# A change to a kernel

A Trainium2 kernel in Tile for eight cores. Each change is traced through the code before it is run; then its result is given, and at the end why.

## The inputs

From the reference program:

~~~python
D_MODEL = 2048
BATCH = 1
SEQ = 256
DEPTH = 2
GRID_W = 64
CTX_LEN = 256
HEAD_DIM = 128
BLOCK = 128
ROPE_THETA = 10000.0
EPS = 1e-6
NEG_INF = -1e30
A_HEADS = 8
A_KV_HEADS = 2
A_GROUP = A_HEADS // A_KV_HEADS
WINDOW = 128
A_WIDTH = A_HEADS * HEAD_DIM
A_KV = A_KV_HEADS * HEAD_DIM
B_WIDTH = 1024
HYENA_ORDER = 2
HYENA_BANDS = 16
HYENA_EMB = 1 + 2 * HYENA_BANDS
HYENA_HID = 64
SHORT_CONV = 3
DECAY_TARGET = 1e-2
DECAY_MAX = abs(math.log(DECAY_TARGET)) / 0.3
DECAY_MIN = abs(math.log(DECAY_TARGET)) / 1.5
C_HEADS = 8
C_KV_HEADS = 2
C_GROUP = C_HEADS // C_KV_HEADS
C_WIDTH = C_HEADS * HEAD_DIM
C_KV = C_KV_HEADS * HEAD_DIM
M_HEADS = 8
Q_LORA = 512
KV_LORA = 256
NOPE_DIM = 128
ROPE_DIM = 64
V_DIM = 128
QK_DIM = NOPE_DIM + ROPE_DIM
M_WIDTH = M_HEADS * V_DIM
BRANCH = A_WIDTH + B_WIDTH
EVEN_SPLIT = (A_WIDTH, A_KV, A_KV, 3 * B_WIDTH, BRANCH)
ODD_SPLIT = (C_WIDTH, C_KV, C_KV, Q_LORA, KV_LORA, ROPE_DIM, BRANCH)
EVEN_IN = sum(EVEN_SPLIT)
~~~

The reference program's inputs, by name, type and shape, before any split over the cores:

~~~text
x: bfloat16 [1, 256, 2048]
c: bfloat16 [1, 2048]
ctx: bfloat16 [1, 256, 2048]
c_ctx: bfloat16 [2048]
ada_w: bfloat16 [2, 2048, 6144]
ada_b: bfloat16 [2, 6144]
norm_g: bfloat16 [2, 2048]
w_out: bfloat16 [2, 2048, 2048]
ev_w_in: bfloat16 [1, 2048, 6656]
ev_qn_g: bfloat16 [1, 128]
ev_kn_g: bfloat16 [1, 128]
ev_sink: bfloat16 [1, 8]
ev_conv_w: bfloat16 [1, 3, 3072]
ev_conv_b: bfloat16 [1, 3072]
hy_w1: bfloat16 [1, 33, 64]
hy_b1: bfloat16 [1, 64]
hy_f1: bfloat16 [1, 64]
hy_w2: bfloat16 [1, 64, 64]
hy_b2: bfloat16 [1, 64]
hy_f2: bfloat16 [1, 64]
hy_w3: bfloat16 [1, 64, 4096]
hy_bias: bfloat16 [1, 2, 1024]
od_w_in: bfloat16 [1, 2048, 4416]
od_qn_g: bfloat16 [1, 128]
od_kn_g: bfloat16 [1, 128]
od_cq_g: bfloat16 [1, 512]
od_ckv_g: bfloat16 [1, 256]
od_wuq: bfloat16 [1, 512, 1536]
od_wukv: bfloat16 [1, 256, 2048]
od_mq_g: bfloat16 [1, 192]
od_mk_g: bfloat16 [1, 192]
~~~

## The kernel

This version passes the check below. Parts that the changes do not touch are left out, as marked.

~~~python
import math
import numpy as np
import ml_dtypes
import concourse.bass as bass
from concourse import mybir
BF = mybir.dt.bfloat16
F32 = mybir.dt.float32
FR = mybir.dt.float32r
ALU = mybir.AluOpType
ACT = mybir.ActivationFunctionType
AX = mybir.AxisListType
CB = ("core_a", "core_b", "hbm")
G8 = [list(range(8))]
EPS = 1e-6
L = 256
def input_shard_spec():
    return {
        "w_out": (None, None, CB),
        "od_wuq": (None, None, CB),
        "od_wukv": (None, None, CB),
        "ev_sink": (None, CB),
    }
def _tables():
    t = {}
    def rope(n_rot):
        pos = np.arange(L)
        row, col = (pos // 64).astype(np.float32), (pos % 64).astype(np.float32)
        nf = n_rot // 4
        inv = (10000.0 ** (-np.arange(nf, dtype=np.float32) / nf)).astype(np.float32)
        ang = np.concatenate([row[:, None] * inv, col[:, None] * inv], -1).astype(np.float32)
        c, s = np.cos(ang).T, np.sin(ang).T
        return np.stack([np.concatenate([c, c], 0), np.concatenate([s, s], 0)], 1).astype(np.float32)
    t["rope128"] = rope(128)
    t["rope64"] = rope(64)
    rx = np.zeros((128, 2, 512), np.float32)
    rx[:, :, 0:256] = t["rope128"]
    rx[:, 0, 256:512] = 1.0
    t["rope128x"] = rx
    def perm(n):
        h = n // 2
        p = np.zeros((n, n), np.float32)
        for d in range(h):
            p[d, d + h] = -1.0
            p[d + h, d] = 1.0
        return p.T.copy()
    t["perm128"] = perm(128)
    t["perm64"] = perm(64)
    n = 2 * L
    tt, ff = np.arange(L)[:, None].astype(np.float64), np.arange(L)[None, :].astype(np.float64)
    ang = 2 * np.pi * ((tt * ff) % n) / n
    fc, fs = np.cos(ang), -np.sin(ang)
    fs[:, 0] = np.cos(np.pi * np.arange(L))
    f = np.concatenate([fc, fs], 1)
    t["dft"] = np.ascontiguousarray(f.reshape(2, 128, 512).transpose(1, 0, 2)).astype(np.float32)
    ic = np.cos(ang).T * 2 / n
    ic[0] /= 2
    isn = -np.sin(ang).T * 2 / n
    isn[0] = np.cos(np.pi * np.arange(L)) / n
    i = np.concatenate([ic, isn], 0)
    t["idft"] = np.ascontiguousarray(i.reshape(4, 128, 256).transpose(1, 0, 2)).astype(np.float32)
    tp = (np.arange(L, dtype=np.float32) / np.float32(L - 1)).astype(np.float32)
# ... lines 62 to 70 left out
    m = np.where(np.abs(q[:, None] - q[None, :]) <= 128, 0.0, -1e30)
    t["mask"] = np.ascontiguousarray(m.reshape(2, 128, 256).transpose(1, 0, 2)).astype(ml_dtypes.bfloat16)
    t["ident"] = np.eye(128, dtype=np.float32)
    return t
def kernel(tc, ins, outs):
    nc = tc.nc
    V, S, P, T, DQ = nc.vector, nc.scalar, nc.gpsimd, nc.tensor, nc.sync
    pid = nc.partition_id()
    tabs = {k: nc.inline_tensor(v, name="tab_" + k) for k, v in _tables().items()}
    ds = bass.ds
    import contextlib
    es = contextlib.ExitStack()
    with es:
        cp = es.enter_context(tc.sbuf_pool(name="cp", bufs=1))
        wp = es.enter_context(tc.sbuf_pool(name="wp", bufs=1))
        phase = [None, None]
        def next_phase(name):
            if phase[0] is not None:
                phase[0].__exit__(None, None, None)
            phase[0] = tc.sbuf_pool(name=name, bufs=1, reuse_waits="tile") if name else None
            if name:
                phase[1] = phase[0].__enter__()
# ... lines 93 to 96 left out
        def acc(shape=(128, 512), dt=F32):
            return accp.tile(list(shape), dt, name="acc", tag="acc")
        def misc(shape=(128, 512), dt=F32):
            return mp.tile(list(shape), dt, name="misc", tag="misc")
        def mm(out, lhsT, rhs, start, stop):
            T.matmul(out, lhsT, rhs, start=start, stop=stop)
        def warm(n):
            pw = misc()
            for i in range(n):
                mm(pw[:], wo0[0][:, 0, 0:128], wo0[0][:, 0:2, :].rearrange("p a n -> p (a n)"), True, True)
        def tmp(shape, dt, tag, bufs=None):
            return phase[1].tile(list(shape), dt, name=tag, tag=tag, bufs=bufs)
        I32 = mybir.dt.int32
        def weave(*gs):
            gs = list(gs)
            while gs:
                for g in list(gs):
                    if next(g, gs) is gs:
                        gs.remove(g)
# ... lines 116 to 130 left out
        def rsqrt(*a, **k):
            weave(rsqrt_g(*a, **k))
        def gathers(items):
            with tc.collective(replica_groups=G8, shared_outs=[d for d, _ in items], sems=len(items)) as cc:
                for i, (d, s) in enumerate(items):
                    cc.remote_dma_broadcast_einops(d, s, remote_sem=cc.sems[i], repeat="R p f -> S p R f")
                for i, (d, s) in enumerate(items):
                    cc.wait_inc(cc.sems[i], 16, acquire=[d])
        EN = mybir.EngineType
        man = tc.manual_schedule(engines={EN.SP, EN.PE, EN.DVE, EN.Activation})
        man.__enter__()
        kvh = pid // 4
        tb = pid % 4
        def after(dst, src):
            DQ.dma_start(out=dst[0:1, 0, 0:2], in_=src[0:1, 0, 0:2])
        hv = cp.tile([4, 64], BF, name="hv")
# ... lines 147 to 155 left out
        for s, nm in enumerate(("x", "ctx")):
            DQ.dma_start(out=xo[:, 2 * s:2 * s + 2, :], in_=ins[nm][0].rearrange("(a p) n -> p a n", p=128)[:, :, ds(pid * 256, 256)])
        ident = cp.tile([128, 128], F32, name="ident")
        DQ.dma_start(out=ident[:], in_=tabs["ident"][:, :])
        adaw = {}
        def load_ada(l, part, hold=False):
            w = wp.tile([128, 16, 256], BF, name=f"ada{l}{part}", tag="ada", bufs=2)
            if hold:
                V.tensor_copy(w[0:1, 0, 0:4], ss[0:1, :])
            DQ.dma_start(out=w[:], in_=ins["ada_w"][l].rearrange("(k p) n -> p k n", p=128)[:, :, ds(pid * 256 + part * 2048, 256)])
            adaw[l, part] = w
        vb = cp.tile([32, 128], BF, name="vb")
        V.memset(vb[:], 0.0)
        ones_m = cp.tile([128, 128], F32, name="ones_m")
        V.memset(ones_m[:], 1.0)
        ones128 = cp.tile([128, 128], FR, name="ones128")
        V.tensor_scalar(ones128[:], ones_m[:], 1.0 / 128, None, op0=ALU.mult)
        ones1 = cp.tile([128, 128], FR, name="ones1")
        V.tensor_copy(ones1[:], ones_m[:])
        onesb = cp.tile([128, 128], BF, name="onesb")
        V.memset(onesb[:], 1.0)
        ss = cp.tile([128, 4], F32, name="ss")
# ... lines 178 to 180 left out
        identb = cp.tile([128, 128], BF, name="identb")
        crow = cp.tile([32, 128], BF, name="crow")
        P.dma_start(out=crow[0:16, :], in_=ins["c"][0].rearrange("(k p) -> k p", p=128))
        P.dma_start(out=crow[16:32, :], in_=ins["c_ctx"][:].rearrange("(k p) -> k p", p=128))
        va = cp.tile([8, 256], BF, name="va")
        P.dma_start(out=va[0:6, :], in_=ins["ada_b"].rearrange("l (t n) -> (l t) n", t=3)[:, ds(pid * 256, 256)])
        P.dma_start(out=va[6:8, :], in_=ins["norm_g"][:, ds(pid * 256, 256)])
        load_ada(0, 1)
        rows = {}
        def vrow(name, src, n, w=128):
            r = sum(x[1] for x in rows.values())
            rows[name] = (r, n)
            DQ.dma_start(out=vb[r:r + n, 0:w], in_=src)
        wev = ins["ev_w_in"][0].rearrange("(k p) n -> p k n", p=128)
        W0 = {}
        def w4(name, shape=(128, 16, 128)):
            return wp.tile(list(shape), BF, name=name, tag="w4", bufs=6)
        def load_w0(name, off, hold=None):
            w = w4("w0" + name)
            if hold is not None:
                after(w, hold)
            DQ.dma_start(out=w[:], in_=wev[:, :, ds(off, 128)])
            W0[name] = w
        HYO = 1536
        load_ada(0, 0, hold=True)
        vrow("cw", ins["ev_conv_w"].rearrange("o t (s n) -> (o t s) n", s=3)[:, ds(pid * 128, 128)], 9)
        vrow("cb", ins["ev_conv_b"].rearrange("o (s n) -> (o s) n", s=3)[:, ds(pid * 128, 128)], 3)
        vrow("hb", ins["hy_bias"][0][:, ds(pid * 128, 128)], 2)
        vrow("eq", ins["ev_qn_g"][:, :], 1)
        vrow("ek", ins["ev_kn_g"][:, :], 1)
        load_w0("z", pid * 128 + HYO + 2048)
        load_w0("x1", pid * 128 + HYO)
        hw3 = tmp((64, 4, 128), BF, "hw3")
        dec = tmp((128, 2, 128), F32, "dec")
# ... lines 215 to 222 left out
        U0 = {(c, hl): wp.tile([128, 8, 512], BF, name=f"U0{c}{hl}", tag="u0" + "abcd"[2 * c + hl]) for c in range(2) for hl in range(2)}
        wod = ins["od_w_in"][0].rearrange("(k p) n -> p k n", p=128)
        w1a = [wp.tile([128, 4, 1024], BF, name=f"w1a{i}") for i in range(2)]
        def load_w1a(i):
            if i > 1:
                w1a.append(wp.tile([128, 4, 1024], BF, name=f"w1a{i}", tag=f"ob{i - 2}"))
            DQ.dma_start(out=w1a[i][:], in_=wod[:, 4 * i:4 * i + 4, 1024:2048])
        def w0tail():
            W0["x2"] = w4("w0x2")
            V.tensor_copy(hw3[0:1, 0, 0:2], us[1, 0][0:1, 0:2])
            V.tensor_copy(W0["x2"][0:1, 0, 0:2], us[1, 1][0:1, 0:2])
            DQ.dma_start(out=hw3[:], in_=ins["hy_w3"][0].rearrange("h (o n) -> h o n", o=4)[:, :, ds(pid * 128, 128)])
            DQ.dma_start(out=dec[:], in_=tabs["decay"][:, :, ds(pid * 128, 128)])
            DQ.dma_start(out=W0["x2"][:], in_=wev[:, :, ds(pid * 128 + HYO + 1024, 128)])
            DQ.dma_start(out=dft[:].bitcast(F32), in_=tabs["dft"][:, :, :])
            DQ.dma_start(out=idft[:].bitcast(F32), in_=tabs["idft"][:, :, :])
            load_w0("gb", pid * 128 + 5632)
            load_w0("k", kvh * 128 + 1024)
            load_w0("v", kvh * 128 + 1280)
            load_w0("q", pid * 128)
            DQ.dma_start(out=r128x[:], in_=tabs["rope128x"][:, :, ds(tb * 128, 128)])
            DQ.dma_start(out=perm[:], in_=tabs["perm128"][:, :])
            DQ.dma_start(out=r128[:], in_=tabs["rope128"][:, :, :])
            DQ.dma_start(out=sink[:], in_=ins["ev_sink"][:, :].to_broadcast([128, 1]))
            DQ.dma_start(out=mask[:], in_=tabs["mask"][:, :, :])
            load_w0("ga", pid * 128 + 4608)
            load_ada(0, 2)
            load_ada(1, 1)
            for i in (1, 0):
                if i == 0:
# ... lines 253 to 255 left out
                    DQ.dma_start(out=perm64[:], in_=tabs["perm64"][:, :])
                    DQ.dma_start(out=r128o[:], in_=tabs["rope128"][:, :, ds(pid * 32, 32)])
                    DQ.dma_start(out=r64o[:], in_=tabs["rope64"][:, :, ds(pid * 32, 32)])
                    DQ.dma_start(out=r64[:], in_=tabs["rope64"][:, :, :])
                R["wo0"].insert(0, w4(f"wo0{i}", (128, 8, 256)))
                DQ.dma_start(out=R["wo0"][0][:], in_=ins["w_out"][0].rearrange("(k p) n -> p k n", p=128)[:, 8 * i:8 * i + 8, :])
            R["w1q"] = w4("w1q")
            DQ.dma_start(out=R["w1q"][:], in_=wod[:, :, ds(pid * 128, 128)])
        R = {"wo0": []}
        w1r = wp.tile([128, 16, 320], BF, name="w1r", tag="w1r")
        wuq = wp.tile([128, 4, 192], BF, name="wuq")
        wukv = wp.tile([128, 2, 256], BF, name="wukv")
        perm64 = cp.tile([64, 64], F32, name="perm64")
        r128o = cp.tile([128, 2, 32], F32, name="r128o")
        r64o = cp.tile([64, 2, 32], F32, name="r64o")
        r64 = cp.tile([64, 2, 256], F32, name="r64")
        dft = wp.tile([128, 2, 512], FR, name="dft", tag="dft")
        idft = wp.tile([128, 4, 256], FR, name="idft", tag="idft")
        r128x = cp.tile([128, 2, 128], F32, name="r128x")
        perm = cp.tile([128, 128], F32, name="perm")
        r128 = cp.tile([128, 2, 256], F32, name="r128")
        sink = cp.tile([128, 1], BF, name="sink")
        mask = cp.tile([128, 2, 256], BF, name="mask")
        def stat_gather(ssl, name):
            SG = cp.tile([128, 8, 4], F32, name="SG" + name)
            gathers([(SG[:], ssl)])
            tot = cp.tile([128, 4], F32, name="tot" + name)
            V.tensor_reduce(tot[:], SG[:].rearrange("p r i -> p i r"), axis=AX.X, op=ALU.add)
            r = cp.tile([128, 4], F32, name="rst" + name)
            rsqrt(r[:], tot[:], 1.0 / 2048, 4)
            return r
        def rows_bc(r, n=4, out=None):
            pb = out if out is not None else misc((128, 512))
            for i in range(n):
                dh = tmp((128, 128), BF, "rdh", 4)
                S.activation(dh[:], identb[:], ACT.Copy, scale=r[:, i:i + 1])
                dl = tmp((128, 128), BF, "rdl", 4)
                V.scalar_tensor_tensor(dl[:], identb[:], r[:, i:i + 1], dh[:], op0=ALU.mult, op1=ALU.subtract)
                mm(pb[:, i * 128:(i + 1) * 128], onesb[:], dh[:], True, False)
                mm(pb[:, i * 128:(i + 1) * 128], onesb[:], dl[:], False, True)
            return pb
# ... lines 297 to 301 left out
        scb = cp.tile([128, 2, 2, 16], BF, name="scb")
        V.tensor_copy(scb[:, 0].rearrange("p s k -> p (s k)"), cs[:])
        V.tensor_tensor(scb[:, 1].rearrange("p s k -> p (s k)"), cs[:], scb[:, 0].rearrange("p s k -> p (s k)"), op=ALU.subtract)
        xown = cp.tile([128, 2, 512], BF, name="xown")
# ... lines 306 to 321 left out
        def ada(l, part):
            ada_post(l, part, ada_mm(l, part))
        def ada_mm(l, part, pa=None):
            pa = misc((128, 2, 2, 2)) if pa is None else pa
            for c in range(2):
                for k in range(16):
                    mm(pa[:, c], adaw[l, part][:, k, c * 128:(c + 1) * 128], scb[:, :, :, k], k == 0, k == 15)
            return pa
        def ada_post(l, part, pa):
            s = tmp((128, 2, 2), F32, "adas", 2)
            r = cp.tile([128, 2, 2], F32, name=f"adar{l}{part}")
            V.tensor_copy(s[:], pa[:, :, 1, :])
            for c in range(2):
                V.scalar_tensor_tensor(r[:, c, :], pa[:, c, 0, :], vaT[:, c, 3 * l + part:3 * l + part + 1], s[:, c, :], op0=ALU.add, op1=ALU.add)
            if part == 1:
                for c in range(2):
                    V.tensor_scalar(r[:, c, :], r[:, c, :], 1.0, vaT[:, c, 6 + l:7 + l], op0=ALU.add, op1=ALU.mult)
            adar[l, part] = r
        TWO_PI = 2 * math.pi
# ... lines 341 to 343 left out
        MAGIC = 12582912.0
        def sin_layer(ps, bi, fi):
            a = tmp((64, 256), F32, "sina")
            V.tensor_scalar(a[:], ps, hvT[:, bi:bi + 1], hvT[:, fi:fi + 1], op0=ALU.add, op1=ALU.mult)
            n = tmp((64, 256), F32, "sinn")
            V.tensor_scalar(n[:], a[:], 1.0 / TWO_PI, MAGIC, op0=ALU.mult, op1=ALU.add)
            V.tensor_scalar(n[:], n[:], MAGIC, None, op0=ALU.subtract)
            for cc_ in (C1, C2, C3):
                V.scalar_tensor_tensor(a[:], n[:], -cc_, a[:], op0=ALU.mult, op1=ALU.add)
            V.tensor_scalar(a[:], a[:], 3.1415925, -3.1415925, op0=ALU.min, op1=ALU.max)
            h = tmp((64, 256), F32, "sinh", 2)
            S.activation(h[:], a[:], ACT.Sin)
            return h
        SG = cp.tile([128, 8, 4], F32, name="SG0")
        gathers([(SG[:], ss[:])])
        vaT = cp.tile([128, 2, 8], F32, name="vaT")
        hvT = cp.tile([64, 4], F32, name="hvT")
        hw1f = tmp((33, 64), F32, "hw1f")
        hw2f = tmp((64, 64), F32, "hw2f")
        def warm0(n):
            pw = misc()
            for _ in range(n):
                mm(pw[:], xo[:, 0, 0:128], xo[:, 0:2, :].rearrange("p a n -> p (a n)"), True, True)
        xa = tmp((128, 2, 512), F32, "xa")
        tot = cp.tile([128, 4], F32, name="tot0")
        rst = cp.tile([128, 4], F32, name="rst0")
        def fill_x():
            yield
            yield
            yield V.tensor_copy(hw1f[:], hw1[:])
            yield V.tensor_copy(hvT[:], phv)
            yield V.tensor_copy(hw2f[:], hw2[:])
            yield V.tensor_copy(vaT[:], pva)
            yield ada_post(0, 1, pa01)
# ... lines 378 to 407 left out
        for c in range(2):
# ... lines 409 to 413 left out
            for s in range(2):
                sl = slice(s * 256, s * 256 + 256)
                V.scalar_tensor_tensor(us[c, 1][:, sl], xa[:, c, sl], adar[0, 0][:, c, s:s + 1], us[c, 0][:, sl], op0=ALU.add, op1=ALU.subtract)
        gathers([(U0[c, hl][:], us[c, hl][:]) for c in range(2) for hl in range(2)])
        w0tail()
        h1 = sin_layer(p1[:], 0, 1)
        wo0, w1q = R["wo0"], R["w1q"]
        def utile():
            return [up.tile([128, 2, 2, 128], F32, name=f"u{i}", tag=f"u{i}") for i in range(2)]
        PIECES = [(c, hl) for c in range(2) for hl in range(2)]
        def piece(ps, nm, pi, last=3, first=0, r0=0, r1=8):
            c, hl = PIECES[pi]
            for R in range(r0, r1):
                mm(ps[:], W0[nm][:, 2 * R + c, :], U0[c, hl][:, R, :], pi == first and R == 0, pi == last and R == 7)
        warm0(12)
        pz, px1, px2, pgb = acc(), acc(), acc(), acc()
# ... lines 430 to 466 left out
        vbT = cp.tile([128, 32], F32, name="vbT")
        V.tensor_copy(vbT[:], pvb[:])
        def vec(name, i=0, n=128):
            c = rows[name][0] + i
            return vbT[0:n, c:c + 1]
        def conv3(ps, si, o=None):
            taps = [vec("cw", 3 * j + si) for j in range(3)]
            o = o if o is not None else tmp((128, 2, 256), F32, f"cv{si}")
            pv = ps[:].rearrange("p (s t) -> p s t", s=2)
            S.activation(o[:], pv, ACT.Identity, scale=taps[1], bias=vec("cb", si))
            V.scalar_tensor_tensor(o[:, :, 1:256], pv[:, :, 0:255], taps[0], o[:, :, 1:256], op0=ALU.mult, op1=ALU.add)
            V.scalar_tensor_tensor(o[:, :, 0:255], pv[:, :, 1:256], taps[2], o[:, :, 0:255], op0=ALU.mult, op1=ALU.add)
            return o
        z = conv3(pz, 2, wp.tile([128, 2, 256], F32, name="cvz", tag="oa"))
# ... lines 481 to 488 left out
        KA = cp.tile([128, 2, 2, 128], F32, name="KA")
        KB = cp.tile([128, 2, 2, 128], F32, name="KB")
        KD = cp.tile([128, 2, 2, 128], F32, name="KD")
# ... lines 492 to 498 left out
        def lc_tr(zt):
            pzt = misc((128, 2, 2, 128))
            for c in range(2):
                for s in range(2):
                    T.transpose(pzt[:, c, s, :], zt[:, s, c * 128:(c + 1) * 128], ident[:])
            zT = tmp((128, 2, 256), FR, "zT")
            S.copy(zT[:], pzt[:].rearrange("p c s n -> p c (s n)"))
            return zT
        def lc_dft(zT, order):
# ... lines 508 to 511 left out
            Y = tmp((128, 4, 2, 128), FR, "Y")
# ... lines 513 to 524 left out
        def lc_inv(Y, zt, order, xm, zname):
            py = misc((128, 2, 256))
            for s in range(2):
                for fc in range(4):
                    mm(py[:, s], Y[:, fc, s, :], idft[:, fc, :], fc == 0, fc == 3)
            zn = tmp((128, 2, 256), F32, zname)
            V.scalar_tensor_tensor(zn[:], zt[:], vec("hb", order), py[:], op0=ALU.mult, op1=ALU.add)
            V.tensor_tensor(zn[:], zn[:], xm, op=ALU.mult)
            return zn
        def tokss(ps, n, d, r_name, its=2):
            sq = tmp((128, 512), FR, "sq")
            S.activation(sq[0:d, 0:n], ps, ACT.Square)
            pss = misc((128, 4, 2))
            for i in range(n // 128):
                mm(pss[:, i, :], sq[0:d, i * 128:(i + 1) * 128], ones1[0:d, 0:2], True, True)
            r = tmp((128, 4), F32, r_name)
            rsqrt(r[:, 0:n // 128], pss[:, 0:n // 128, 0], 1.0 / d, n // 128, its=its)
            return r
        def gained(ps, g, n, d=128):
            o = tmp((128, 512), F32, "hq", 2)
            S.activation(o[0:d, 0:n], ps, ACT.Copy, scale=g)
            return o
        def headnorm(ps, g, n, d=128):
            r = tokss(ps, n, d, "hnr")
            o = gained(ps, g, n, d)
            pb = rows_bc(r, n // 128)
            V.tensor_tensor(o[0:d, 0:n], o[0:d, 0:n], pb[0:d, 0:n], op=ALU.mult)
            return o
        def rope(o, n, tab, pm, d=128):
            pr = misc((128, 512))
            mm(pr[0:d, 0:n], pm, o[0:d, 0:n], True, True)
            m = tmp((128, 256), F32, "ropem")
            V.tensor_tensor(m[0:d, 0:n], pr[0:d, 0:n], tab[:, 1, :], op=ALU.mult)
            m2 = tmp((128, 256), F32, "ropem2")
            V.tensor_tensor(m2[0:d, 0:n], o[0:d, 0:n], tab[:, 0, :], op=ALU.mult)
            V.tensor_tensor(o[0:d, 0:n], m2[0:d, 0:n], m[0:d, 0:n], op=ALU.add)
        def split(dst, src):
            S.copy(dst[0], src)
            V.tensor_tensor(dst[1], src, dst[0], op=ALU.subtract)
        def gate(ps, n=512, tag="gate"):
            th = tmp((128, n), F32, "gth")
            S.activation(th[:, 0:n], ps, ACT.Tanh, scale=0.5)
            g = tmp((128, n), F32, tag)
            V.scalar_tensor_tensor(g[:, 0:n], th[:, 0:n], 1.0, ps, op0=ALU.add, op1=ALU.mult)
            return g
# ... lines 570 to 573 left out
        Y = lc_dft(zT, 0)
# ... lines 575 to 581 left out
        Y = lc_dft(zT, 1)
# ... lines 583 to 602 left out
        OB = [wp.tile([128, 8, 512], BF, name=f"OB{i}", tag=f"ob{i}") for i in range(2)]
        KVG0 = wp.tile([128, 8, 384], BF, name="KVG0", tag="oa")
        gsets = [(OB[0][:], obhl[0][:]), (OB[1][:], obhl[1][:]), (KVG0[:], kvs[:])]
        cctx = tc.collective(replica_groups=G8, shared_outs=[d for d, _ in gsets], sems=3)
        cc = cctx.__enter__()
        for i in range(2):
            cc.remote_dma_broadcast_einops(gsets[i][0], gsets[i][1], remote_sem=cc.sems[i], repeat="R p f -> S p R f")
        pssk = misc((128, 2))
        mm(pssk[:], sqk[:], ones1[:, 0:2], True, True)
# ... lines 612 to 621 left out
        split((kvs[:, 0:128], kvs[:, 128:256]), kn[:, 0:128])
        cc.remote_dma_broadcast_einops(gsets[2][0], gsets[2][1], remote_sem=cc.sems[2], repeat="R p f -> S p R f")
        for i in range(3):
            cc.wait_inc(cc.sems[i], 16, acquire=[gsets[i][0]])
        cctx.__exit__(None, None, None)
        V.tensor_copy(w1a[0][0:1, 0, 0:2], kvs[0:1, 128:130])
# ... lines 628 to 636 left out
        for c in range(2):
            DQ.dma_start(out=ada12[c][:], in_=ins["ada_w"][1].rearrange("(k p) n -> p k n", p=128)[:, :, ds(pid * 256 + 4096 + c * 128, 128)])
        qsc = cp.tile([128, 4], F32, name="qsc")
        V.tensor_scalar(qsc[:, 0:1], vec("eq"), 128 ** -0.5, None, op0=ALU.mult)
# ... lines 641 to 643 left out
        nsk = cp.tile([128, 2], F32, name="nsk")
# ... lines 645 to 650 left out
        def pga0(r0, r1):
            for R in range(r0, r1):
                mm(pga[:], W0["ga"][:, 2 * R, :], U0[0, 0][:, R, :], R == 0, False)
# ... lines 654 to 669 left out
        PASS = ((0, 0), (0, 1), (1, 0))
        def sm_max(ps, nk, nr, snk=None):
            m = tmp((128, 1), F32, "sm_m", 4)
            V.tensor_reduce(m[:], ps[:, 0:nk], axis=AX.X, op=ALU.max)
            nm = tmp((128, 1), F32, "sm_nm", 4)
            if snk is not None:
                V.tensor_scalar(nm[:], m[:], nr, snk[:, 1:2], op0=ALU.mult, op1=ALU.min)
            else:
                V.tensor_scalar(nm[:], m[:], nr, None, op0=ALU.mult)
            return nm
        def sm_exp(ps, nk, nm, r, snk=None):
            e = tmp((128, 512), BF, "sm_e", 3)
            zs = tmp((128, 2), F32, "sm_z", 4)
            S.activation(e[:, 0:nk], ps[:, 0:nk], ACT.Exp, bias=nm[:], scale=r, accum_out=zs[:, 0:1])
            if snk is not None:
                S.activation(zs[:, 1:2], snk[:, 0:1], ACT.Exp, bias=nm[:])
            return e, zs
        def sm_diag(zs, snk=None):
            if snk is not None:
                V.tensor_tensor(zs[:, 0:1], zs[:, 0:1], zs[:, 1:2], op=ALU.add)
            rz = tmp((128, 1), F32, "sm_rz", 4)
            V.reciprocal(rz[:], zs[:, 0:1])
            dg = tmp((128, 128), BF, "sm_dg", 4)
            V.tensor_scalar(dg[:], identb[:], rz[:], 0.5, op0=ALU.mult, op1=ALU.mult)
            return dg
        def softmax(ps, nk, nr, r, snk=None):
            e, zs = sm_exp(ps, nk, sm_max(ps, nk, nr, snk), r, snk)
            return e, sm_diag(zs, snk)
        def av(e, dg, nk, oT, q0, vch):
            pp = misc((128, 512))
            n = nk // 128
            for c in range(n):
                mm(pp[:, c * 128:(c + 1) * 128], e[:, c * 128:(c + 1) * 128], dg[:], True, True)
            pT = tmp((128, 512), BF, "sm_pT", 2)
            V.tensor_copy(pT[:, 0:nk], pp[:, 0:nk])
            for c in range(n):
                mm(oT[:, q0:q0 + 128], vch(c), pT[:, c * 128:(c + 1) * 128], c == 0, c == n - 1)
        nrq0 = tmp((128, 4), F32, "nrq0")
        V.tensor_scalar(nrq0[:], rq0[:, 0:4], -1.0, None, op0=ALU.mult)
        def score0(qt):
            lat = qt < 2
            nk, k0 = (512, 0) if lat else (256, 256)
            ps = up.tile([128, 512], F32, name="ps", tag=f"u{qt % 2}") if qt != 2 else acc()
            for n_, (a, b) in enumerate(PASS):
                mm(ps[:, 0:nk], qhl[:, a, qt * 128:(qt + 1) * 128], khl[:, b, k0:512], n_ == 0, n_ == 2 and not lat)
            if lat:
                mm(ps[:, 0:256], identb[:], mask[:, qt, :], False, True)
            return ps
        NK0 = (512, 512, 256, 256)
        def max0(ps, qt):
            return sm_max(ps, NK0[qt], nrq0[:, qt:qt + 1], nsk)
        def exp0(ps, nm, qt):
            return sm_exp(ps, NK0[qt], nm, rq0[:, qt:qt + 1], nsk)
        def av0(e, dg, qt):
            av(e, dg, NK0[qt], po, qt * 128, (lambda c: v0[:, c, :]) if qt < 2 else (lambda c: v0[:, 2 + c, :]))
        pys = [acc((128, 2, 256)), acc((128, 2, 256))]
        def wout0(c, ob_, w, first, last, ss_=(0, 1), t0=0, r0=0, r1=8):
            for R in range(r0, r1):
                for s in ss_:
                    mm(pys[s][:, c, :], w[:, R, c * 128:(c + 1) * 128], ob_[:, R, s * 256 - t0:s * 256 - t0 + 256], first and c == 0 and R == 0, last and c == 1 and R == 7)
        def pT0_of(qt):
            e, zs = ez[qt]
            n = NK0[qt] // 128
            pp = misc((128, 512))
            for c in range(n):
                mm(pp[:, c * 128:(c + 1) * 128], e[:, c * 128:(c + 1) * 128], dgs[qt][:], True, True)
            pT = tmp((128, 512), BF, "sm_pT", 2)
            (S.copy if qt % 2 else V.tensor_copy)(pT[:, 0:n * 128], pp[:, 0:n * 128])
            return pT
        def av0(pT, qt):
            n, c0 = NK0[qt] // 128, 0 if qt < 2 else 2
            for c in range(n):
                mm(po[qt // 2][:, qt % 2 * 128:qt % 2 * 128 + 128], v0[:, c0 + c, :], pT[:, c * 128:(c + 1) * 128], c == 0, c == n - 1)
# ... lines 743 to 755 left out
        gA = cp.tile([128, 2, 2], F32, name="gA")
        xA = wp.tile([128, 2, 512], F32, name="xA", tag="u0b")
# ... lines 758 to 767 left out
        po[0] = up.tile([128, 256], F32, name="po0", tag="u0")
# ... lines 769 to 774 left out
        OA = [wp.tile([128, 8, 256], BF, name=f"OA{s}", tag="oa" if s == 0 else "idft") for s in range(2)]
        B1 = cp.tile([128, 8, 2, 4], BF, name="B1")
        cctx = tc.collective(replica_groups=G8, shared_outs=[B1[:], OA[0][:], OA[1][:]], sems=3)
        cc = cctx.__enter__()
        V.tensor_tensor(oa[0][:], po[0][:], ga[:, 0:256], op=ALU.mult)
        cc.remote_dma_broadcast_einops(OA[0][:], oa[0][:], remote_sem=cc.sems[1], repeat="R p f -> S p R f")
        dgs.append(sm_diag(ez[3][1], nsk))
        wout0(1, OB[0], wo0[1], True, False)
# ... lines 783 to 785 left out
        V.tensor_tensor(oa[1][:], po[1][:, 0:256], ga[:, 256:512], op=ALU.mult)
        cc.remote_dma_broadcast_einops(OA[1][:], oa[1][:], remote_sem=cc.sems[2], repeat="R p f -> S p R f")
        ada(1, 0)
        b1 = tmp((128, 2, 2, 2), BF, "b1")
        V.tensor_copy(b1[:, :, 0, :], adar[1, 0][:])
        V.tensor_tensor(b1[:, :, 1, :], adar[1, 0][:], b1[:, :, 0, :], op=ALU.subtract)
        cc.remote_dma_broadcast_einops(B1[:].rearrange("p r c x -> p r (c x)"), b1[:].rearrange("p c h s -> p (c h s)"), remote_sem=cc.sems[0], repeat="R p f -> S p R f")
        for i, d in enumerate((B1[:], OA[0][:], OA[1][:])):
            cc.wait_inc(cc.sems[i], 16, acquire=[d])
        cctx.__exit__(None, None, None)
        V.tensor_tensor(gA[:], adar[0, 2][:], adar[1, 1][:], op=ALU.mult)
# ... lines 797 to 802 left out
        w1a.append(wp.tile([128, 4, 1024], BF, name="w1a2", tag="ob0"))
# ... lines 804 to 807 left out
        def load_w1g(h):
            DQ.dma_start(out=w1g[h][:], in_=wod[:, :, ds(pid * 128 + 2368 + 1024 * h, 128)])
        wo1 = [w4(f"wo1{i}", (128, 8, 256)) for i in range(2)]
        def load_wo1(i):
            DQ.dma_start(out=wo1[i][:], in_=ins["w_out"][1].rearrange("(k p) n -> p k n", p=128)[:, 8 * i:8 * i + 8, :])
        pbias = up.tile([128, 14, 4], F32, name="pbias", tag="u0")
        V.memset(pbias[64:128, 2, :], 0.0)
        next_phase("p3")
        def w1col(k, off, w):
            return w1a[k // 4][:, k % 4, off:off + w] if off < 1024 else w1r[:, k, off - 1024:off - 1024 + w]
        TOFF = [(1024, 128), (1152, 128), (512, 128), (640, 128), (768, 128), (896, 128), (0, 128), (128, 128), (1280, 64), (256, 128), (384, 128)]
        def bias_mm(ps, wk, w):
            for k in range(16):
                mm(ps, wk(k), B1[:, k // 2, k % 2, :], k == 0, k == 15)
        hs = wp.tile([128, 2, 512], F32, name="hs", tag="ada", bufs=2)
        sq1 = wp.tile([128, 2, 512], FR, name="sq1", tag="idft")
        ha = wp.tile([128, 2, 512], F32, name="ha", tag="ada", bufs=2)
        ut = wp.tile([128, 8, 2, 2, 2, 32], BF, name="ut", tag="u0d")
        ul = [tmp((128, 2, 256), BF, f"ul{i}") for i in range(2)]
        Utok = wp.tile([128, 8, 256], BF, name="Utok", tag="dft")
        UG = [wp.tile([128, 8, 512], BF, name=f"UG{i}", tag="u0" + "ca"[i]) for i in range(2)]
        SG1 = cp.tile([128, 8, 4], F32, name="SG1")
        Bg = cp.tile([128, 8, 4], F32, name="Bg")
        ss1 = cp.tile([128, 4], F32, name="ss1")
        cctx = tc.collective(replica_groups=G8, shared_outs=[Utok[:], SG1[:], UG[0][:], UG[1][:], Bg[:]], sems=5)
        cc = cctx.__enter__()
        SL = [slice(0, 256), slice(256, 512)]
        for s in range(2):
            for c in range(2):
                wout0(c, OA[s], wo0[0], False, True, (s,), s * 256)
        for s in range(2):
            for c in range(2):
                V.scalar_tensor_tensor(ha[:, c, SL[s]], pys[s][:, c, :], gA[:, c, s:s + 1], xA[:, c, SL[s]], op0=ALU.mult, op1=ALU.add)
            for c in range(2):
                src = ha[:, c, SL[s]].rearrange("p (S t) -> p S t", S=8)
                S.copy(ut[:, :, c, 0, s, :], src)
                V.tensor_tensor(ut[:, :, c, 1, s, :], src, ut[:, :, c, 0, s, :], op=ALU.subtract)
        cc.remote_dma_broadcast_einops(Utok[:], ut[:].rearrange("p S c h s t -> p S (c h s t)"), remote_sem=cc.sems[0], rearrange="R p S f -> S p R f")
        for s in range(2):
            for c in range(2):
# ... lines 848 to 850 left out
        def wm(k):
            if k % 6 == 5:
                mm(pw[:], wo0[0][:, 0, 0:128], wo0[0][:, 0:2, :].rearrange("p a n -> p (a n)"), True, True)
# ... lines 854 to 858 left out
        for k in range(16):
            mm(pbias[:, 3, :], w1a[k // 4][:, k % 4, ds(pid * 128, 128)], B1[:, k // 2, k % 2, :], False, k == 15)
            if k % 4 == 3:
                wm(5)
        bown = tmp((128, 4, 4), F32, "bown")
        V.tensor_copy(bown[:], pbias[:, 0:4, :])
        cc.remote_dma_broadcast_einops(Bg[:], bown[:, 3, :], remote_sem=cc.sems[4], repeat="R p f -> S p R f")
        pss = misc((128, 4, 2))
        for i in range(4):
# ... lines 868 to 871 left out
        V.tensor_copy(ss1[:], pss[:, :, 0])
        cc.remote_dma_broadcast_einops(SG1[:].rearrange("p r i -> p r i"), ss1[:], remote_sem=cc.sems[1], repeat="R p f -> S p R f")
        for c in range(2):
            S.copy(ul[0][:, c, :].rearrange("p (S t) -> p S t", S=8), ut[:, :, c, 0, 0, :])
            V.tensor_copy(ul[1][:, c, :].rearrange("p (S t) -> p S t", S=8), ut[:, :, c, 1, 0, :])
        for i in range(2):
            cc.remote_dma_broadcast_einops(UG[i][:], ul[i][:].rearrange("p c t -> p (c t)"), remote_sem=cc.sems[2 + i], repeat="R p f -> S p R f")
        for i, d in ((0, Utok[:]), (1, SG1[:]), (4, Bg[:]), (2, UG[0][:]), (3, UG[1][:])):
            cc.wait_inc(cc.sems[i], 16, acquire=[d])
        cctx.__exit__(None, None, None)
        bias = tmp((128, 11, 2), F32, "bias")
# ... lines 883 to 890 left out
        UT = Utok[:].rearrange("p r (c h x) -> p r c h x", c=2, h=2)
        def tproj(ps, ti, n=64, hl=2):
            off, w = TOFF[ti]
            for h in range(hl):
                for k in range(16):
                    mm(ps, w1col(k, off, w), UT[:, k // 2, k % 2, h, 0:n], h == 0 and k == 0, h == hl - 1 and k == 15)
# ... lines 897 to 899 left out
        tot1 = cp.tile([128, 4], F32, name="tot1")
        V.tensor_reduce(tot1[:], SG1[:].rearrange("p r i -> p i r"), axis=AX.X, op=ALU.add)
        rst1 = cp.tile([128, 4], F32, name="rst1")
# ... lines 903 to 910 left out
        pown = up.tile([128, 2, 32], F32, name="pown", tag="u1")
# ... lines 912 to 914 left out
        def bc_f32(pb, r, n, p=128, w=128):
            for i in range(n):
                d = tmp((128, 128), F32, "bcd", 6)
                if i % 2 == 0:
                    S.activation(d[0:p, 0:w], ident[0:p, 0:w], ACT.Copy, scale=r[:, i:i + 1])
                else:
                    V.tensor_scalar(d[0:p, 0:w], ident[0:p, 0:w], r[:, i:i + 1], None, op0=ALU.mult)
                mm(pb[:, i * w:(i + 1) * w], ones_m[0:p, :], d[0:p, 0:w], True, True)
            return pb
        for a in range(2, 4):
            tproj(pmq[:, a, :], 2 + a, 32)
        def scaled(*a, **k):
            out = []
            for _ in scaled_g(out, *a, **k):
                pass
            return out[0]
        def scaled_g(out, ps, ti, na, p=128, lat=False, tag="t"):
            n = 32 if lat else 64
            t = tmp((128, na, n), F32, tag)
            out.append(t)
            r = rown[0:p, 0, :] if lat else rown[0:p].rearrange("p s t -> p (s t)")
            yield V.tensor_tensor(t[0:p], ps, r.unsqueeze(1).to_broadcast([p, na, n]), op=ALU.mult)
            if lat:
                yield V.tensor_tensor(t[0:p], t[0:p], bias[0:p, ti:ti + na, 0:1].to_broadcast([p, na, n]), op=ALU.add)
            else:
                tv = t[0:p].rearrange("p a (s t) -> p a s t", s=2)
                yield V.tensor_tensor(tv, tv, bias[0:p, ti:ti + na, :].unsqueeze(3).to_broadcast([p, na, 2, 32]), op=ALU.add)
        def sqr(t, p, na, n, tag):
            q = tmp((128, na, n), FR, tag)
            S.activation(q[0:p], t[0:p], ACT.Square)
            return q
        def colsum(ps, q, p, idx, n):
            for j, a in enumerate(idx):
                mm(ps, q[0:p, a, 0:n], ones1[0:p, 0:2], j == 0, j == len(idx) - 1)
# ... lines 949 to 970 left out
        def fill_k():
            for _ in range(4):
                yield
            yield from scaled_g(otk, pk1[:], 0, 2, tag="tk")
        weave(rsqrt_g(ra[:], xa_[:], None, 2, p=64), fill_k())
        tk = otk[0]
        pa12 = up.tile([128, 2, 2, 2], F32, name="pa12", tag="u0")
        def pa12_mm(c):
            for k in range(16):
                mm(pa12[:, c], ada12[c][:, k, :], scb[:, :, :, k], k == 0, k == 15)
# ... lines 981 to 993 left out
        pmv = up.tile([128, 2, 64], F32, name="pmv", tag="u1")
# ... lines 995 to 1000 left out
        KVa = wp.tile([128, 8, 512], BF, name="KVa", tag="u0b")
        KVb = wp.tile([128, 8, 512], BF, name="KVb", tag="u0d")
        cctx = tc.collective(replica_groups=G8, shared_outs=[KVa[:], KVb[:]], sems=2)
        cc = cctx.__enter__()
        dr = [tmp((128, 128), F32, f"bcr{i}") for i in range(2)]
        for i in range(2):
# ... lines 1007 to 1011 left out
        def fill_a():
            yield V.tensor_tensor(mkv_v[:, :, 1, :], tmkv[:], mkv_v[:, :, 0, :], op=ALU.subtract)
            yield V.tensor_tensor(mq_v[:, :, 1, :], tmq[:], mq_v[:, :, 0, :], op=ALU.subtract)
            cc.remote_dma_broadcast_einops(KVa[:], KSa[:], remote_sem=cc.sems[0], repeat="R p f -> S p R f")
            V.tensor_copy(w1g[0][0:1, 0, 0:2], KSa[0:1, 0:2])
            load_w1g(0)
            tv_ = tmp((128, 2, 64), F32, "tv")
            yield V.tensor_tensor(tv_[:], pmv[:], rown[:].rearrange("p s t -> p (s t)").unsqueeze(1).to_broadcast([128, 2, 64]), op=ALU.mult)
            yield
            yield V.tensor_tensor(vs_v[:].rearrange("p a (s t) -> p a s t", s=2), tv_[:].rearrange("p a (s t) -> p a s t", s=2), bias[:, 2:4, :].unsqueeze(3).to_broadcast([128, 2, 2, 32]), op=ALU.add)
# ... lines 1022 to 1026 left out
        def q1mm(n):
            for k in range(nq[0], nq[0] + n):
                mm(pq1[:, 0:256], w1q[:, k % 16, :], ugr(k % 16, k // 16), k == 0, k == 31)
            nq[0] += n
        q1mm(12)
        h1r = wp.tile([128, 2, 256], F32, name="h1r", tag="ada", bufs=2)
# ... lines 1033 to 1061 left out
        split((mkr_v[0:64, 0, :], mkr_v[0:64, 1, :]), tmr[0:64, 0, :])
        cc.remote_dma_broadcast_einops(KVb[:], KSb[:], remote_sem=cc.sems[1], repeat="R p f -> S p R f")
        for i, d in enumerate((KVa[:], KVb[:])):
            cc.wait_inc(cc.sems[i], 16, acquire=[d])
        cctx.__exit__(None, None, None)
        V.tensor_copy(w1g[1][0:1, 0, 0:2], KSb[0:1, 0:2])
# ... lines 1068 to 1070 left out
        def mqg(a, h):
            o = 256 + 64 * a + 32 * h
            return KVa[:, :, o:o + 32]
        def mkvg(a, h):
            o = 128 * a + 64 * h
            return KVa[:, :, o:o + 64]
        def krg(h):
            return KVb[0:64, :, 384 + 64 * h:448 + 64 * h]
        pg1 = [None, None]
        def gproj(h, k0, k1_):
            if k0 == 0:
                pg1[h] = acc()
                bias_mm(pg1[h][:, 256:260], lambda k: w1g[h][:, k, :], 128)
            for k in range(k0, k1_):
                mm(pg1[h][:, 0:256], w1g[h][:, k, :], ugr(k, 0), k == 0, k == 15)
# ... lines 1086 to 1090 left out
        pqn = up.tile([128, 512], F32, name="pqn", tag="u0")
# ... lines 1092 to 1094 left out
        pqr = up.tile([128, 512], F32, name="pqr", tag="u1")
# ... lines 1096 to 1126 left out
        k1 = wp.tile([128, 2, 8, 64], BF, name="k1", tag="ob0")
        KG = KVb[:, :, 0:256].rearrange("p r (a f) -> p r a f", a=2)
        P.tensor_copy(k1[:].rearrange("p h r t -> p r h t"), KG[:, :, ds(kvh, 1), :].rearrange("p r o (h t) -> p r (o h) t", h=2))
        v1T = tmp((128, 8, 64), BF, "v1T")
        VG = KVb[:, :, 256:384].rearrange("p r (a t) -> p r a t", a=2)
        P.tensor_copy(v1T[:], VG[:, :, ds(kvh, 1), :].rearrange("p r o t -> p r (o t)"))
        mkvh = wp.tile([128, 2, 512], BF, name="mkvh", tag="ob1")
# ... lines 1134 to 1139 left out
        kmn = wp.tile([128, 512], F32, name="kmn", tag="w1a0")
# ... lines 1141 to 1146 left out
        def ggate(h):
            V.tensor_copy(gb1[:, h, 0:1], pg1[h][:, 258:259])
            t = tmp((128, 256), F32, "tg", 2)
            yield V.tensor_tensor(t[:], pg1[h][:, 0:256], rbS[:, 0:256], op=ALU.mult)
            V.tensor_tensor(gb1[:, h, 1:2], pg1[h][:, 256:257], gb1[:, h, 0:1], op=ALU.add)
            V.tensor_scalar(gb1[:, h, 0:1], gb1[:, h, 1:2], 0.5, None, op0=ALU.mult)
            yield
            th = tmp((128, 256), F32, "gth2", 2)
            yield S.activation(th[:], t[:], ACT.Tanh, scale=0.5, bias=gb1[:, h, 0:1])
            yield V.tensor_scalar(t[:], t[:], gb1[:, h, 1:2], None, op0=ALU.add)
            g1[h] = tmp((128, 256), F32, f"gate1{h}")
            yield V.scalar_tensor_tensor(g1[h][:], th[:], 1.0, t[:], op0=ALU.add, op1=ALU.mult)
        def score_c(qt):
            qs = slice(qt * 128, (qt + 1) * 128)
            ps = acc()
            for n_, (a, b) in enumerate(PASS):
                mm(ps[:], q1hl[:, a, qs], k1[:, b].rearrange("p r t -> p (r t)"), n_ == 0, n_ == 2)
            return ps
# ... lines 1165 to 1168 left out
        def fill_q():
            m3 = tmp((128, 256), F32, "ropem2")
            yield V.tensor_tensor(m3[0:64], qmr[:], r64[:, 0, :], op=ALU.mult)
            m4 = tmp((128, 256), F32, "ropem")
            yield
            yield V.tensor_tensor(m4[0:64], prr[0:64, 0:256], r64[:, 1, :], op=ALU.mult)
            yield
            yield V.tensor_tensor(qmr[:], m3[0:64], m4[0:64], op=ALU.add)
# ... lines 1177 to 1184 left out
        gproj(0, 0, 8)
        prq = misc((128, 512))
        psq = misc((128, 2, 2))
        mm(prq[:, 0:256], perm[:], q1[:, 0:256], True, True)
        for i in range(2):
            mm(psq[:, i, :], sq_q[:, i * 128:(i + 1) * 128], ones1[:, 0:2], True, True)
        pvm = acc((128, 4, 128))
        for c in range(4):
            for a in range(2):
                mm(pvm[:, c, :], mkvh[:, a, c * 128:(c + 1) * 128], wukv[:, a, 128:256], a == 0, a == 1)
        rr = tmp((128, 2), F32, "rr")
        V.scalar_tensor_tensor(rr[:], xm_[:, 4:6], -2.0, rmm[:, 4:6], op0=ALU.mult, op1=ALU.mult)
        V.tensor_scalar(nr[:, 2:4], rmm[:, 4:6], -1.0, None, op0=ALU.mult)
        V.tensor_tensor(rr[:], rr[:], rmm[:, 6:8], op=ALU.mult)
        dk, dq = [], []
        for r_, n_, dl_ in ((rmm, 4, dk), (rr, 2, dq)):
            for i in range(n_):
                d = tmp((128, 128), F32, "bcd", 6)
                dl_.append(d)
                if i % 2 == 0:
                    S.activation(d[:], ident[:], ACT.Copy, scale=r_[:, i:i + 1])
                else:
                    V.tensor_scalar(d[:], ident[:], r_[:, i:i + 1], None, op0=ALU.mult)
        m2 = tmp((128, 256), F32, "ropem2")
        V.scalar_tensor_tensor(qmnhl[:, 1, :], pqn[:, 0:256], qsc[:, 2:3], qmnhl[:, 0, :], op0=ALU.mult, op1=ALU.subtract)
        V.tensor_tensor(m2[:], q1[:, 0:256], r128[:, 0, :], op=ALU.mult)
        m = tmp((128, 256), F32, "ropem")
        rq1 = tmp((128, 2), F32, "rq1")
        rq1_chain = rsqrt_g(rq1[:], psq[:, 0:2, 0], 1.0 / 128, 2)
        vm = tmp((128, 4, 128), BF, "vm")
        S.copy(vm[:], pvm[:])
        pkb = up.tile([128, 512], F32, name="pkb", tag="u0")
        for i in range(4):
            mm(pkb[:, i * 128:(i + 1) * 128], ones_m[:], dk[i][:], True, True)
        pqb = up.tile([128, 512], F32, name="pqb", tag="u1")
        for i in range(2):
            mm(pqb[:, i * 128:(i + 1) * 128], ones_m[:], dq[i][:], True, True)
        def fill_b():
            yield V.tensor_tensor(m[:], prq[:, 0:256], r128[:, 1, :], op=ALU.mult)
            yield
            yield V.tensor_tensor(q1[:, 0:256], m2[:], m[:], op=ALU.add)
            S.copy(q1hl[:, 0, :], q1[:, 0:256])
            yield
            yield
            yield V.tensor_tensor(q1hl[:, 1, :], q1[:, 0:256], q1hl[:, 0, :], op=ALU.subtract)
            yield V.tensor_tensor(kmn[:], kmn[:], pkb[:], op=ALU.mult)
            S.copy(kmnhl[:, 0, :], kmn[:])
            yield V.tensor_tensor(qmr[:], qmr[:], pqb[0:64, 0:256], op=ALU.mult)
            S.copy(qmrhl[:, 0, :], qmr[:])
            yield
            P.tensor_tensor(kmnhl[:, 1, :], kmn[:], kmnhl[:, 0, :], op=ALU.subtract)
            yield
            yield V.tensor_tensor(qmrhl[:, 1, :], qmr[:], qmrhl[:, 0, :], op=ALU.subtract)
        kmnhl = tmp((128, 2, 512), BF, "kmnhl")
        weave(rq1_chain, fill_b())
        V.tensor_scalar(nr[:, 0:2], rq1[:], -1.0, None, op0=ALU.mult)
        def score_m(qt):
            qs = slice(qt * 128, (qt + 1) * 128)
            ps = up.tile([128, 512], F32, name="psm", tag=f"u{qt}")
            for n_, (a, b) in enumerate(PASS):
                mm(ps[:], qmnhl[:, a, qs], kmnhl[:, b, :], n_ == 0, False)
            for n_, (a, b) in enumerate(PASS):
                mm(ps[:], qmrhl[:, a, qs], krg(b), False, n_ == 2)
            return ps
        def pT_of(e, dg, on_act):
            pp = misc((128, 512))
            for c in range(4):
                mm(pp[:, c * 128:(c + 1) * 128], e[:, c * 128:(c + 1) * 128], dg[:], True, True)
            pT = tmp((128, 512), BF, "sm_pT", 2)
            (S.copy if on_act else V.tensor_copy)(pT[:], pp[:])
            return pT
        def av1(pT, oT, q0, v):
            for c in range(4):
                mm(oT[:, q0:q0 + 128], v[:, c, :], pT[:, c * 128:(c + 1) * 128], c == 0, c == 3)
        gproj(0, 8, 16)
        sc = [score_c(0)]
        pvv = misc((128, 4, 128), BF)
        for c in range(4):
            T.transpose(pvv[:, c, :], v1T[:, 2 * c:2 * c + 2, :].rearrange("p r t -> p (r t)"), identb[:])
        sc.append(score_c(1))
        nmc, ezc = [], []
        nmc.append(sm_max(sc[0], 512, nr[:, 0:1]))
        ezc.append(sm_exp(sc[0], 512, nmc[0], rq1[:, 0:1]))
        gproj(1, 0, 4)
        sm_ = [score_m(0), score_m(1)]
        nmc.append(sm_max(sc[1], 512, nr[:, 1:2]))
        ezc.append(sm_exp(sc[1], 512, nmc[1], rq1[:, 1:2]))
        v1 = tmp((128, 4, 128), BF, "v1")
        S.copy(v1[:], pvv[:])
        dgc = [sm_diag(ezc[0][1])]
        g0, g1_ = ggate(0), ggate(1)
        for _ in range(3):
            next(g0)
        nmm = [sm_max(sm_[0], 512, nr[:, 2:3])]
        ezm = [sm_exp(sm_[0], 512, nmm[0], rmm[:, 4:5])]
        pT = pT_of(ezc[0][0], dgc[0], True)
        dgc.append(sm_diag(ezc[1][1]))
        next(g0)
        nmm.append(sm_max(sm_[1], 512, nr[:, 3:4]))
        ezm.append(sm_exp(sm_[1], 512, nmm[1], rmm[:, 5:6]))
        pT2 = pT_of(ezc[1][0], dgc[1], False)
        for _ in g0:
            pass
        gproj(1, 4, 8)
        po1 = [acc(), acc()]
        av1(pT, po1[0], 0, v1)
        gproj(1, 8, 16)
        av1(pT2, po1[1], 0, v1)
        o1 = {(h, i): tmp((128, 128), BF, f"o1{h}{i}") for h in range(2) for i in range(2)}
        OG = {(h, i): wp.tile([128, 8, 128], BF, name=f"OG{h}{i}", tag=("oa", "w1a0", "idft", "w1r")[2 * h + i]) for h in range(2) for i in range(2)}
        cctx = tc.collective(replica_groups=G8, shared_outs=[t[:] for t in OG.values()], sems=4)
        cc = cctx.__enter__()
        def send_o(h, i, po):
            V.tensor_tensor(o1[h, i][:], po[:, 0:128], g1[h][:, i * 128:(i + 1) * 128], op=ALU.mult)
            cc.remote_dma_broadcast_einops(OG[h, i][:], o1[h, i][:], remote_sem=cc.sems[2 * h + i], repeat="R p f -> S p R f")
        send_o(0, 0, po1[0])
        dgm = [sm_diag(ezm[0][1])]
        dgm.append(sm_diag(ezm[1][1]))
        send_o(0, 1, po1[1])
        pT = pT_of(ezm[0][0], dgm[0], True)
        pT2 = pT_of(ezm[1][0], dgm[1], True)
        next(g1_)
        next(g1_)
        next(g1_)
        for _ in g1_:
            pass
        po2 = [acc(), acc()]
        av1(pT, po2[0], 0, vm)
        av1(pT2, po2[1], 0, vm)
        for i in range(2):
            send_o(1, i, po2[i])
        for k_ in OG:
            cc.wait_inc(cc.sems[2 * k_[0] + k_[1]], 16, acquire=[OG[k_][:]])
        cctx.__exit__(None, None, None)
        fo = [tmp((128, 256), BF, f"fo{a}") for a in range(2)]
        pf = [acc(), acc()]
        for a in range(2):
            for R in range(8):
                mm(pf[a][:, 0:256], OG[0, a][:, R, :], wo1[0][:, R, :], R == 0, False)
        for a in range(2):
            for R in range(8):
                mm(pf[a][:, 0:256], OG[1, a][:, R, :], wo1[1][:, R, :], False, R == 7)
            ft = tmp((128, 256), F32, "ft", 2)
            V.tensor_tensor(ft[:], pf[a][:, 0:256], grow[:], op=ALU.mult)
            V.tensor_tensor(fo[a][:], ft[:], h1r[:, a, :], op=ALU.add)
        FO = [wp.tile([128, 8, 256], BF, name=f"FO{a}", tag="u0" + "ca"[a]) for a in range(2)]
        gathers([(FO[a][:], fo[a][:]) for a in range(2)])
        for a in range(2):
            DQ.dma_start(out=outs[0][0, a * 128:(a + 1) * 128, :].rearrange("p (r n) -> p r n", r=8), in_=FO[a][:])
        man.__exit__(None, None, None)
        next_phase(None)
~~~

## The check

Each version is built for the chip and then run in the instruction-level simulator with its race detector on. The run must end, and the outputs must be finite and agree with the reference within bounds. A version can fail by a data race, a semaphore race, a deadlock, NaN or inf, wrong values, a read of memory that it has not written, or a refusal by the build. The simulator fills memory that was never written with NaN and refuses most reads of bytes that still belong to an earlier tile. Tile gives a tile its slot at its first write; tiles of one tag take their slots in the order in which the code first writes them, while other ready work may be reordered; a deadlock over slots is found when the kernel is built.

## Change 1, to the kernel above

~~~diff
--- before.py
+++ after.py
@@ -3,6 +3,8 @@
 import ml_dtypes
 import concourse.bass as bass
 from concourse import mybir
+from concourse.libnrt import PhysicalAddress
+from concourse.replica_groups import get_dma_mask_from_physical, logical_to_physical_core_id
 BF = mybir.dt.bfloat16
 F32 = mybir.dt.float32
 FR = mybir.dt.float32r
@@ -1328,7 +1330,20 @@
             V.tensor_tensor(ft[:], pf[a][:, 0:256], grow[:], op=ALU.mult)
             V.tensor_tensor(fo[a][:], ft[:], h1r[:, a, :], op=ALU.add)
         FO = [wp.tile([128, 8, 256], BF, name=f"FO{a}", tag="u0" + "ca"[a]) for a in range(2)]
-        gathers([(FO[a][:], fo[a][:]) for a in range(2)])
+        with tc.collective(replica_groups=G8, shared_outs=[t[:] for t in FO], sems=2) as cc:
+            for arm in tc.SwitchCoreId([EN.Pool]):
+                rank, first, me = arm.logical % 8, arm.logical - arm.logical % 8, int(arm) % 128
+                def phys(r):
+                    return logical_to_physical_core_id(first + r, arm.node_id_4, trn_type="TRN2")
+                def mask(r):
+                    return get_dma_mask_from_physical(phys(r), phys(0))
+                assert phys(rank) == me
+                root = PhysicalAddress.from_phys(phys(0), node_id=arm.node_id_4)
+                for a in range(2):
+                    cc.remote_dma(FO[a][:, rank, :], fo[a][:], remote_sem=cc.sems[a], pid=root.pnc, routing_id=root.rid, dma_engine_mask=mask(rank))
+                for a in range(2):
+                    if rank == 0:
+                        cc.wait_inc(cc.sems[a], sum(mask(r).bit_count() for r in range(8)), acquire=[FO[a][:]])
         for a in range(2):
             DQ.dma_start(out=outs[0][0, a * 128:(a + 1) * 128, :].rearrange("p (r n) -> p r n", r=8), in_=FO[a][:])
         man.__exit__(None, None, None)
~~~

### Trace

Step 1. The diff, in order.
- Hunk 1 imports `PhysicalAddress`, `get_dma_mask_from_physical` and `logical_to_physical_core_id`. No buffer is touched.
- Hunk 2 removes `gathers([(FO[a][:], fo[a][:]) for a in range(2)])`: two broadcasts and two waits of 16.
- It adds a collective with `shared_outs=[t[:] for t in FO]` and `sems=2`, and a switch over core ids on Pool, one arm per core.
- Each arm issues two `cc.remote_dma` into `FO[a][:, rank, :]`, at the physical core of rank 0.
- The waits `cc.wait_inc(cc.sems[a], ...)`, with `acquire=[FO[a][:]]`, stand under `if rank == 0`.
- The two output DMAs after it, `in_=FO[a][:]`, are unchanged and outside the switch.

Step 2. Imports and names. `EN` is set earlier by `EN = mybir.EngineType`, before `man`. `G8` is module-level. The helper `mask` shares its name with the SBUF tile `mask` only if it rebinds it. It does rebind it, because the `def` sits in the body of `kernel`. The tile's last printed use is in `score0`, through `mask[:, qt, :]`. That closure is used in the first layer, traced long before this point, so the later rebinding changes no emitted instruction. `w0tail`, also a closure over `mask`, is called once right after the U0 gather. `rank`, `first`, `me`, `phys` and `root` are not read by any later printed line.

Step 3. Shapes. `fo[a]` is `[128, 256]` BF, 512 bytes per partition. `FO[a]` is `[128, 8, 256]` BF, 4096 bytes per partition. `FO[a][:, rank, :]` is `[128, 256]`, so source and destination agree in dtype and shape. Rank 0 fills bytes 0 to 511, rank 3 bytes 1536 to 2047, rank 7 bytes 3584 to 4095. The eight writes per tile are disjoint and cover the tile completely. Dim 0 is the partitions on both sides. Overlap between writers is ruled out by these ranges.

Step 4. Space. No pool tile is added; `FO` keeps its tags `u0c` and `u0a`, whose slots already held `UG[0]` and `UG[1]` of 8192 bytes. Growth is zero.

Step 5. Does the semaphore count on rank 0 come out? On rank 0 both semaphores receive increments from eight senders. The target is `sum(mask(r).bit_count() for r in range(8))`, and sender `r` uses `dma_engine_mask=mask(rank)` with the same function. If each engine in the mask posts one increment, the sums match term by term for a = 0 and a = 1. The Trainium skill describes participating engines each posting a +1 for local DMAs; for a remote DMA with a mask it does not say. The two tiles use separate semaphores, so increments for `FO[1]` cannot fill the count for `FO[0]`. No wrong count can be shown from the printed lines.

Step 6. Can the remote write land before rank 0 has released `UG`? Both `FO` tiles are listed in `shared_outs`, as in the removed `gathers`, which used the same collective call for the same slots. The last readers of `UG` are the projections through `ugr`, whose definition is left out. The collective's entry is what ties senders to the receiver's slot, and it is kept with `replica_groups=G8`. Nothing printed shows that protection missing.

Step 7. The sources. `fo[a]` is written by V in `V.tensor_tensor(fo[a][:], ft[:], h1r[:, a, :], op=ALU.add)` before the switch in program order, and Tile tracks the dependence to the Pool instructions. Pool reads SBUF only here; PSUM is not involved. Legal for the engine.

Step 8. Now run the arms by hand for `FO`.
- Core of rank 0: sends its part to itself, receives seven more, waits on both semaphores, acquires `FO[0]` and `FO[1]`. Its output DMAs then read 8 x 512 bytes per partition, all written.
- Core of rank 3: `root` is `phys(0)`, so both sends go to the other core's SBUF. Its own `FO[0][:, 3, :]` names only the address in the root's memory. No wait follows, because `rank == 0` is false.
- Core of rank 7: the same. No sender names it as destination.

So who writes `FO` locally on ranks 1 to 7? In the removed version every core broadcast with `repeat="R p f -> S p R f"`, S being the receivers, and each core waited 16 on its own semaphore. Both the write and the wait are gone on seven cores.

Step 9. Is the read there also gone? The lines are `DQ.dma_start(out=outs[0][0, a * 128:(a + 1) * 128, :].rearrange("p (r n) -> p r n", r=8), in_=FO[a][:])`, in a Python loop over `a` after the switch closes. No arm, no `pid` test and no `rank` test surrounds them. They are issued on SP of all eight cores. On rank 3 the read covers all 4096 bytes per partition of a tile with no local write. These bytes lie in the slots `u0c` and `u0a`, where `UG[0]` and `UG[1]` wrote 8192 bytes earlier. The read therefore meets bytes of an earlier tile, and the simulator refuses such a read.

Step 10. Could something count as a write of `FO` on those cores? `shared_outs` names it as a destination, and Tile may give it its slot through the recorded remote writes, but no data arrives. A slot assignment does not put output values into the bytes. If the refusal were missed, the seven cores would store old `UG` bytes into their own `outs[0]`, which matters only if those outputs are compared. The printed lines do not show whether only the root's output counts.

Step 11. Could the run hang first? Rank 0's waits have all eight senders, and none of the senders waits on anything later. No cycle appears.

Step 12. Weighing. Legality, disjointness and the root's counts hold as far as printed. The certain fault is that seven of eight cores read `FO[0]` at the first output DMA though nothing has written it there. It happens on every schedule. A refused read of stale bytes comes before any comparison of values. The forecast is that the version fails by reading memory that still holds another tile's data; the remaining doubt is whether the non-root reads are policed at all.

Verdict before the run: it reads memory that it has not written, or goes out of bounds (chance of passing: 23 in 100).

### Result

The version read memory that it had not written, or went out of bounds.

~~~text
concourse.bass_interp.WorkerFailure: Worker process crashed during simulation: 2 (exit code 1), 3 (exit code 1), 4 (exit code 1), 6 (exit code 1), 7 (exit code 1), 8 (exit code 1)
Worker 2 raised RuntimeError: Attempt to read data for sbuf tensor FO0_2479 (id: 351) accessed memory that's potentially conflicting with
- UG0_1305 (line 830, id: 214)
(The other workers' errors are in this exception's `raised`, and on stderr.)
~~~

## Trying a fix

Step 9 found it: `FO0_2479` meets `UG0_1305` in slot `u0c`, and worker 2 is the first of six reported. This repair confines both `outs[0]` stores to rank 0; the existing `rank == 0` branch, after each acquiring wait, already does so and keeps the root-only gather.

~~~diff
--- before.py
+++ after.py
@@ -1345,6 +1345,5 @@
                     if rank == 0:
                         cc.wait_inc(cc.sems[a], sum(mask(r).bit_count() for r in range(8)), acquire=[FO[a][:]])
-        for a in range(2):
-            DQ.dma_start(out=outs[0][0, a * 128:(a + 1) * 128, :].rearrange("p (r n) -> p r n", r=8), in_=FO[a][:])
+                        P.dma_start(out=outs[0][0, a * 128:(a + 1) * 128, :].rearrange("p (r n) -> p r n", r=8), in_=FO[a][:])
         man.__exit__(None, None, None)
         next_phase(None)
~~~

Only rank 0 now reads `FO`, and a read inside its arm waits for that arm's count, so no core reads old `UG` bytes. The stores move from SP to Pool, the engine of the switch. The risks are a read placed before the collective closes, a wrong engine count on the root, and a comparison that also covers the other seven cores' outputs, which now stay unwritten. The last risk weighs most. Chance of passing: 66 in 100.

The patched version passed the check.

The pass confirms that rank 0's own stores, with the declared counts, satisfy this check, and that it does not need the other seven cores' outputs; the patched version was not run on a chip. The patch cures the fault and keeps the sends into one root. It gives up the stores into `outs[0]` on ranks 1 to 7 and moves the root's from SP to Pool. No other printed line reads `FO`.

## Why change 1 failed

The rule that decides the case comes from the check: most reads of bytes that still belong to an earlier tile are refused, and the read of `FO[0]` by the output DMA is one of them. Before the change `gathers` protected the two stores, because it broadcast every core's part to all eight and made each core's later reads wait for them. On a chip seven cores would likely store stale `UG` bytes in their own outputs and leave rank 0's result alone.

The trace in hindsight. Steps 8 and 9 decided it: no sender names the cores of ranks 1 to 7, and the stores have no rank test.

Step 8 is false in "No wait follows" and in "Both the write and the wait are gone on seven cores": the write is gone, but a dependent after the join waits for the largest count over the arms, and the join pads the others. Its root that "waits on both semaphores" executes nothing at that line either; `wait_inc` declares, and the later reads wait. A wait does not bring data, so the forecast held all the same.

Steps 2 and 6 rested on left-out lines, and step 6's "ties senders to the receiver's slot" was a guess. The first result settles step 12's doubt: reads on ranks other than 0 are policed. The patched version, which stores nothing on those ranks, passed; that settles the open point of step 10 for this check.

To carry over. When an all-to-all broadcast is narrowed to sends into one root, list every read of the destination tile that still runs on the other cores, and who writes those bytes there first.
